# A change to a kernel

A Trainium2 kernel in Tile. Each change is traced through the code before it is run; then its result is given, and at the end why.

## The inputs

From the reference program:

~~~python
D_MODEL = 1024
BATCH = 1
SEQ = 128
DEPTH = 1
DEC_BATCH = 1
DEC_SEQ = 1024
PAST_LEN = 128
GRID_W = 64
RWKV_WIDTH = D_MODEL // 2
HEAD_SIZE = 64
RWKV_HEADS = RWKV_WIDTH // HEAD_SIZE
CONV_WIDTH = D_MODEL - RWKV_WIDTH
CONV_GROUPS = 8
DECAY_LORA = 64
AAA_LORA = 64
GATE_LORA = 128
D_FF = 4 * D_MODEL
RWKV_SPLITS = (RWKV_WIDTH, RWKV_WIDTH, RWKV_WIDTH, DECAY_LORA, DECAY_LORA, AAA_LORA, AAA_LORA, GATE_LORA)
RWKV_OFFSETS = [int(o) for o in np.cumsum(RWKV_SPLITS)[:-1]]
RWKV_COLS = int(sum(RWKV_SPLITS))
IN_COLS = RWKV_COLS + 3 * CONV_WIDTH
NORM_EPS = 1e-6
GN_EPS = HEAD_SIZE * 1e-5
kernel_name = "hybrid_rwkv7_shortconv_diffusion_step"
_first_inputs = setup_inputs
_narrow_inputs = setup_inputs
~~~

The reference program's inputs, by name, type and shape:

~~~text
x_prompt: float32 [1, 128, 1024]
x_sample: float32 [1, 1024, 1024]
c: float32 [1, 1024]
state_rwkv_fwd: float32 [1, 1, 8, 64, 64]
state_rwkv_bwd: float32 [1, 1, 8, 64, 64]
c_ctx: float32 [1024]
w_mod: float32 [1, 1024, 6144]
b_mod: float32 [1, 6144]
norm1_g: float32 [1, 1024]
w_in: float32 [1, 1024, 3456]
mu_shift: float32 [1, 1920]
w0_f: float32 [1, 512]
w_w2_f: float32 [1, 64, 512]
w0_b: float32 [1, 512]
w_w2_b: float32 [1, 64, 512]
a0_f: float32 [1, 512]
w_a2_f: float32 [1, 64, 512]
a0_b: float32 [1, 512]
w_a2_b: float32 [1, 64, 512]
w_g2: float32 [1, 128, 512]
k_k: float32 [1, 512]
k_a: float32 [1, 512]
r_k: float32 [1, 8, 64]
ln_x_w: float32 [1, 512]
ln_x_b: float32 [1, 512]
conv_w: float32 [1, 3, 512]
conv_gain: float32 [1, 512]
w_out: float32 [1, 1024, 1024]
norm2_g: float32 [1, 1024]
w_ff1: float32 [1, 1024, 4096]
w_ff2: float32 [1, 4096, 1024]
final_g: float32 [1024]
~~~

## The kernel

This version passes the check below. Parts that the changes do not touch are left out, as marked.

~~~python
from contextlib import ExitStack
import concourse.bass as bass
import concourse.tile as tile
from concourse import mybir
from concourse._compat import with_exitstack
F32 = mybir.dt.float32
F32R = mybir.dt.float32r
F16 = mybir.dt.float16
AF = mybir.ActivationFunctionType
ALU = mybir.AluOpType
PSUM = bass.MemoryType.PSUM
DRAM = bass.MemoryType.DRAM
D = 1024
KD = D // 128
NT = 1152
TT = NT // 128
C = 64
NCH = NT // C
DFF = 4096
KAPPA = 0.6065306597126334
NN = 3
NW = NT // NN
class Order:
    HOP = {("pe", "dve"): 205.0, ("pe", "act"): 205.0, ("dve", "pe"): 170.0, ("act", "pe"): 185.0,
           ("act", "dve"): 150.0, ("dve", "act"): 130.0, ("act", "pool"): 170.0, ("pool", "dve"): 80.0,
           ("dve", "pool"): 150.0, ("pool", "act"): 110.0, ("pool", "pe"): 150.0}
    SLACK = 60.0
    LOAD = 1290.0
    TICK, COLUMNS = 10240.0 / 3, 3000.0
    class Task:
        def __init__(self, od, prio, gen, need=1):
            self.gen, self.prio, self.need = gen, prio, need
            self.ops, self.cond, self.ready, self.eager = [], None, None, False
            self.at = 0.0
            od.count += 1
            self.n = od.count
    def __init__(self):
        self.free = {"pe": 0.0, "dve": 0.0, "act": 0.0, "pool": 0.0, "dma": 0.0}
        self.log = {}
        self.columns = {}
        self.table = None
        self.sub = 0.0
        self.cur = None
        self.count = 0
        self.tasks = []
        self.banks, self.refs, self.held = {}, {}, set()
    @staticmethod
    def box(ap):
        st = ap.ap[0][0]
        p0, f0 = (ap.offset // st, ap.offset % st) if st else (0, ap.offset)
        f1 = f0 + sum((n - 1) * s for s, n in ap.ap[1:]) + 1
        return ap.tensor.name, p0, p0 + ap.ap[0][1], f0, f1
    def room(self, ap):
        b = self.box(ap)
        return (b[0], 0, 128, 0, 1 << 20) if b[0] in self.banks else b
    def start(self, eng, bi, bo, pe=None):
        t = 0.0
        if pe:
            t = self.sub + pe[1] * (1 if self.warm(self.sub) else 2)
        for wr, bs in ((False, bi), (True, bo)):
            for nm, p0, p1, f0, f1 in bs:
                for q0, q1, g0, g1, te_, en, w in self.log.get(nm, ()):
                    if (wr or w or nm in self.banks) and p0 < q1 and q0 < p1 and f0 < g1 and g0 < f1 and en != eng:
                        t = max(t, te_ + self.HOP.get((en, eng), 70.0))
        return t
    def emit(self, opts, outs, ins, fn, tail=0.0, pe=None, table=None):
        op = (opts, [self.room(a) for a in outs], [self.room(a) for a in ins], fn, tail, pe, table,
              self.cur is not None and self.cur.eager)
        if self.cur is None:
            return self.issue(op, self.choose(op)[1])
        for b in op[1] + op[2]:
            if b[0] in self.refs:
                self.refs[b[0]] += 1
        self.cur.ops.append(op)
    def post(self, fn):
        if self.cur is None:
            fn()
        else:
            self.cur.ops.append((None, (), (), fn, 0.0, None, None, False))
    def choose(self, op, at=0.0):
        best = None
        for eng, dur in op[0]:
            t = max(self.free[eng], self.start(eng, op[2], op[1], op[5]), at)
            u = max(t, self.free[eng] + self.switch(op))
            if best is None or u + dur < best[2]:
                best = (t if op[7] else u, eng, u + dur)
        return best
    def switch(self, op):
        return self.LOAD if op[6] and op[6] != self.table else 0.0
    def warm(self, t):
        return self.columns.get(int(t / self.TICK) - 1, 0.0) >= self.COLUMNS
    def behind(self, target, grace):
        k = int(self.now / self.TICK)
        return self.columns.get(k, 0.0) < target * (self.now / self.TICK - k) - grace
    def idle(self):
        return not any(t.ops for t in self.tasks)
    def issue(self, op, eng, at=0.0):
        opts, bo, bi, fn, tail, pe, table, _ = op
        t = max(self.free[eng] + self.switch(op), self.start(eng, bi, bo, pe), at)
        self.table = table or self.table
        d = dict(opts)[eng]
        if pe:
            k = int(t / self.TICK)
            if not self.warm(t):
                d *= 2
            self.columns[k] = self.columns.get(k, 0.0) + pe[0]
            self.sub = t + d * (0.5 if pe[2] else 0.0)
        e = self.free[eng] = t + d
        for w, bs in ((False, bi), (True, bo)):
            for nm, p0, p1, f0, f1 in bs:
                l = self.log.setdefault(nm, [])
                l.append((p0, p1, f0, f1, e + tail, eng, w))
                if len(l) > 40:
                    del l[0]
        return fn(eng)
    def last(self, name):
        l = self.log.get(name)
        return max(e[4] for e in l) if l else 0.0
    def free_banks(self):
        return [n for n, r in self.refs.items() if not r and n not in self.held]
    def bank(self):
        fr = self.free_banks()
        assert fr, "no bank left"
        n = min(fr, key=self.last)
        if self.cur is not None:
            self.fresh.append(n)
            self.held.add(n)
        return self.banks[n]
    def wait(self, t):
        self.cur.at = max(self.cur.at, t)
    def spawn(self, *a):
        self.tasks.append(Order.Task(self, *a))
    def advance(self, t):
        self.cur, self.fresh = t, []
        try:
            t.cond = next(t.gen)
        except StopIteration:
            t.gen = None
        self.cur = None
        for n in self.fresh:
            self.held.discard(n)
        t.ready = None
    def run(self, tasks):
        for t in tasks:
            self.spawn(*t)
        self.now = 0.0
        while self.tasks:
            moved = True
            while moved:
                moved = False
                for t in sorted(self.tasks, key=lambda t: (t.prio, t.n)):
                    while True:
                        while t.ops and t.ops[0][0] is None:
                            t.ops.pop(0)[3]()
                            moved = True
                        if t.ops or t.gen is None:
                            break
                        if t.cond is not None and not t.cond():
                            break
                        if len(self.free_banks()) < t.need:
                            break
                        self.advance(t)
                        moved = True
                self.tasks = [t for t in self.tasks if t.ops or t.gen is not None]
            best = None
            for t in self.tasks:
                if not t.ops:
                    continue
                if t.ready is None:
                    t.ready = self.choose(t.ops[0], t.at)
                s, eng, _ = t.ready
                if s < self.free[eng]:
                    t.ready = self.choose(t.ops[0], t.at)
            cand = [t for t in self.tasks if t.ops]
            if not cand:
                assert not self.tasks, "no task can go on"
                break
            f = min(cand, key=lambda t: (t.ready[0], t.prio, t.n))
            s0, eng = f.ready[0], f.ready[1]
            t = min((t for t in cand if t.ready[1] == eng and t.ready[0] <= s0 + self.SLACK),
                    key=lambda t: (t.prio, t.ready[0], t.n))
            r = self.choose(t.ops[0], t.at)
            if r != t.ready:
                t.ready = r
                if r[1] != eng or r[0] > s0 + self.SLACK:
                    continue
            op = t.ops.pop(0)
            for b in op[1] + op[2]:
                if b[0] in self.refs:
                    self.refs[b[0]] -= 1
            self.now = r[0]
            self.issue(op, r[1], t.at)
            t.ready, t.at = None, t.at if t.ops else 0.0
# ... lines 194 to 201 left out
):
    nc = tc.nc
    te, ve, se, ge, sy = nc.tensor, nc.vector, nc.scalar, nc.gpsimd, nc.sync
    od = Order()
    def size(ap):
        n = 1
        for _, c in ap.ap[1:]:
            n *= c
        return n
    def in_psum(ap):
        return ap.space == PSUM
    def aps(*xs):
        return [x for x in xs if isinstance(x, bass.AP)]
    def act(out, in_, func=AF.Copy, **kw):
        x = aps(kw.get("scale"), kw.get("bias"))
        d = (52 if in_psum(in_) else 94) + 47 * len(x) + size(in_) / 1.2
        od.emit([("act", d)], [out] + aps(kw.get("accum_out")), [in_] + x,
                lambda e: se.activation(out=out, in_=in_, func=func, **kw),
                table={AF.Ln: "ln", AF.Exp: "exp", AF.Tanh: "exp"}.get(func))
    def engines(eng, d):
        return [(e, d[e]) for e in ((eng,) if isinstance(eng, str) else eng)]
    ENG = {"dve": ve, "act": se, "pool": ge}
    def tt(out, a, b, op, eng="dve"):
        n = size(out)
        eng = ("dve", "pool") if eng == "any" else eng
        od.emit(engines(eng, {"dve": 69 + n * 1.04, "pool": 150 + n * 2.1}), [out], [a, b],
                lambda e: ENG[e].tensor_tensor(out=out, in0=a, in1=b, op=op))
    def tsc(out, a, s1, op0, s2=None, op1=None, eng="dve"):
        n, x = size(out), aps(s1, s2)
        d = {"dve": 69 + 61 * len(x) + n * (1.04 if in_psum(a) or in_psum(out) else 0.52),
             "pool": 260 + n * 3.4}
        def fn(e):
            if op1 is None:
                return ENG[e].tensor_scalar(out=out, in0=a, scalar1=s1, scalar2=None, op0=op0)
            return ENG[e].tensor_scalar(out=out, in0=a, scalar1=s1, scalar2=s2, op0=op0, op1=op1)
        od.emit(engines(eng, d), [out], [a] + x, fn)
    def stt(out, a, s, b, op0, op1):
        od.emit([("dve", 69 + size(out) * 1.04 + 61 * len(aps(s)))], [out], [a, b] + aps(s),
                lambda e: ve.scalar_tensor_tensor(out=out, in0=a, scalar=s, in1=b, op0=op0, op1=op1))
    def cp(out, in_, eng=("dve", "act")):
        n = size(out)
        d = {"dve": 69 + n * (1.04 if in_psum(in_) else 0.52), "act": (52 if in_psum(in_) else 94) + n / 1.2,
             "pool": 150 + n * 2.1}
        od.emit(engines(eng, d), [out], [in_],
                lambda e: se.activation(out=out, in_=in_, func=AF.Copy) if e == "act"
                else ENG[e].tensor_copy(out=out, in_=in_))
    def mul(out, in_, s):
        n = size(out)
        d = {"dve": 130 + n * (1.04 if in_psum(in_) else 0.52), "act": (99 if in_psum(in_) else 141) + n / 1.2}
        od.emit(engines(("dve", "act"), d), [out], [in_, s],
                lambda e: se.activation(out=out, in_=in_, func=AF.Copy, scale=s) if e == "act"
                else ve.tensor_scalar(out=out, in0=in_, scalar1=s, scalar2=None, op0=ALU.mult))
    def lin(out, in_, s, b, eng=("dve", "act")):
        n = size(out)
        d = {"dve": 191 + n * (1.04 if in_psum(in_) else 0.52), "act": (146 if in_psum(in_) else 188) + n / 1.2}
        od.emit(engines(eng, d), [out], [in_, s, b],
                lambda e: se.activation(out=out, in_=in_, func=AF.Identity, scale=s, bias=b) if e == "act"
                else ve.tensor_scalar(out=out, in0=in_, scalar1=s, scalar2=b, op0=ALU.mult, op1=ALU.add))
    def scan(out, a, b):
        od.emit([("dve", 80 + size(out) * 1.04)], [out], [a, b],
                lambda e: ve.tensor_tensor_scan(out=out, data0=a, data1=b, initial=0.0, op0=ALU.mult, op1=ALU.add))
    def fill(out, v):
        od.emit([("pool", 80 + size(out) * 0.9)], [out], [], lambda e: ge.memset(out, v))
    def pe_op(out, lhsT, rhs, fn):
        n, m = size(rhs), size(lhsT)
        f32 = lhsT.dtype == F32
        ldw = (m / 1.2 if lhsT.dtype != F16 else 20.0) + 5.0
        part = n * (2 if f32 else 1) / 2.4
        d = (part + max(part, ldw) if f32 else max(part, 26.0)) + 2.0
        if f32 and m == 64:
            d = max(80.0, 0.75 * d)
        elif f32 and m == 32:
            d /= 4
        cols = n * m * lhsT.ap[0][1] / 16384.0 * (4 if f32 else 1)
        od.emit([("pe", d)], [out], [lhsT, rhs], fn, 0.0, (cols, ldw, f32))
    def mm(out, lhsT, rhs, start=True, stop=True, **kw):
        pe_op(out, lhsT, rhs, lambda e: te.matmul(out, lhsT=lhsT, rhs=rhs, start=start, stop=stop, **kw))
    def tr(out, in_, identity):
        pe_op(out, in_, identity, lambda e: te.transpose(out=out, in_=in_, identity=identity))
    def dma(out, in_):
        n = size(out) * 4 * out.ap[0][1]
        od.emit([("dma", max(480.0, n / 350.0))], [out], [in_], lambda e: sy.dma_start(out=out, in_=in_), 1900.0)
    def split(src, hi, lo, eng="dve"):
        cp(hi, src)
        tt(lo, src, hi.bitcast(F32), ALU.subtract, eng)
    const = ctx.enter_context(tc.tile_pool(name="const", bufs=1))
    l_pool = ctx.enter_context(ExitStack())
    lp = l_pool.enter_context(tc.tile_pool(name="lora", bufs=1, side="right"))
    dram = ctx.enter_context(tc.tile_pool(name="dram", bufs=1, space=DRAM))
    p1 = ctx.enter_context(tc.tile_pool(name="p1", bufs=1))
    raws = [p1.tile([128, KD, 128], F32, name=f"raw{i}") for i in range(2)]
    w2s = [p1.tile([128, 2, KD, 128], F32R, name=f"w2_{i}") for i in range(2)]
    h_pool = ctx.enter_context(ExitStack())
    hT = h_pool.enter_context(tc.tile_pool(name="hT", bufs=1)).tile([128, 2, KD, NT], F32R, name="hT")
    q_pool = ctx.enter_context(ExitStack())
    hp = q_pool.enter_context(tc.tile_pool(name="hp", bufs=1))
    bon_d = dram.tile([4, 128, NT], F32, name="bon_d")
    qr_d = dram.tile([4, 2, 128, NCH, 2 * C], F32, name="qr_d")
    kb_d = dram.tile([4, 2, 128, NCH, 2 * C], F32, name="kb_d")
    v_d = dram.tile([4, 128, NCH, C], F32, name="v_d")
    o_d = dram.tile([8, 128, NT], F32, name="o_d")
    x1_d = dram.tile([TT, 128, D], F32, name="x1_d")
    gate_d = dram.tile([2, 2, D], F32, name="gate_d")
    def x_rows(i):
        return x_prompt[0] if i == 0 else x_sample[0, (i - 1) * 128:i * 128, :]
    def y_rows(i):
        return y_prompt[0] if i == 0 else y_sample[0, (i - 1) * 128:i * 128, :]
    HALF = ((0, slice(0, 64)), (1, slice(64, 128)))
    psum = ctx.enter_context(ExitStack())
    banks = psum.enter_context(tc.tile_pool(name="banks", bufs=1, space=PSUM))
    psum.enter_context(tc.manual_schedule())
    bank_t = [banks.tile([128, 512], F32, name=f"bank{i}") for i in range(8)]
    for b in bank_t:
        nm = od.box(b)[0]
        od.banks[nm], od.refs[nm] = b, 0
    def ps_get(shape, dt=F32):
        b = od.bank()
        n = 1
        for x in shape[1:]:
            n *= x
        v = (b if dt == F32 else b.bitcast(dt))[:, 0:n]
        if len(shape) == 3:
            v = v.rearrange("p (a b) -> p a b", b=shape[2])
        elif len(shape) == 4:
            v = v.rearrange("p (a b c) -> p a b c", b=shape[2], c=shape[3])
        return v
    def flag(f, *a):
        od.post(lambda: f(*a))
    def mark(d, key, v=True):
        od.post(lambda: d.__setitem__(key, v))
    def count(d, key=0):
        od.post(lambda: d.__setitem__(key, (d.get(key, 0) if isinstance(d, dict) else d[key]) + 1))
    def hold(ps):
        b = od.box(ps)[0]
        od.fresh.remove(b)
        return b
    def free(b):
        flag(od.held.discard, b)
    def part(state, end):
        while not end():
            if state[1] is not None:
                yield lambda: end() or state[1]()
                if not state[1]():
                    return
            try:
                state[1] = next(state[0])
            except StopIteration:
                return
            yield
    ident = const.tile([128, 128], F32, name="ident")
    ge.memset(ident, 1.0)
    ge.affine_select(out=ident, in_=ident, pattern=[[-1, 128]], compare_op=ALU.is_equal,
                     fill=0.0, base=0, channel_multiplier=1)
    sc_t = const.tile([128, KD, 32], F32, name="sc")
    fill(sc_t, 0.0)
    sc = sc_t[:, :, 0:2]
    sel = const.tile([128, 2], F32, name="sel")
    ge.tensor_tensor(out=sel, in0=ident[:, 0:2], in1=ident[:, 32:34], op=ALU.add)
    for i in (64, 96):
        ge.tensor_tensor(out=sel, in0=sel, in1=ident[:, i:i + 2], op=ALU.add)
    eps = const.tile([128, 3], F32, name="eps")
# ... lines 363 to 365 left out
    ident16 = const.tile([128, 128], F16, name="ident16")
    nident16 = const.tile([128, 128], F16, name="nident16")
    eye16 = lp.tile([128, C], F16, name="eye16")
    ones_blk = hp.tile([128, 128], F32, name="ones_blk")
    mean_blk = lp.tile([128, 128], F32, name="mean_blk")
    ones_full = const.tile([128, 128], F32, name="ones_full")
    scan_m = hp.tile([128, 6, C + 1], F32, name="scan_m")
    wmask = lp.tile([128, 2, 128], F32, name="wmask")
    lmask = lp.tile([128, 2, 6, C], F16, name="lmask")
    def aff(t, pattern, op, v, base, cm):
        od.emit([("pool", 200 + size(t) * 2.1)], [t], [t],
                lambda e: ge.affine_select(out=t, in_=t, pattern=pattern, compare_op=op, fill=v, base=base,
                                           channel_multiplier=cm))
    def mask_task():
        fill(ones_blk, 0.0)
        fill(ones_blk[0:64, 0:64], 1.0)
        fill(ones_blk[64:128, 64:128], 1.0)
        fill(scan_m, 1.0)
        fill(scan_m[:, :, 0:1], 0.0)
        cp(ident16, ident, ("pool",))
        tsc(nident16, ident, -1.0, ALU.mult, eng="pool")
        for h, p in HALF:
            cp(eye16[p], ident[p, p], ("pool",))
        tsc(mean_blk, ones_blk, 1.0 / 64, ALU.mult, eng="pool")
        fill(ones_full, 1.0)
        fill(wmask, 1.0)
        fill(lmask, 0.0)
        yield
        for h, p in HALF:
            for d in range(2):
                sg = 1 if d == 0 else -1
                aff(wmask[p, d, 0:64], [[sg, 64]], ALU.is_gt, 0.0, 0, -sg)
                aff(wmask[p, d, 64:128], [[sg, 64]], ALU.is_ge, 0.0, 0, -sg)
                for l in range(6):
                    k = 1 << l
                    n, m = C // (2 * k), lmask[p, d, l, :]
                    v = m.rearrange("p (n two k) -> p n two k", two=2, k=k)[:, :, d, :]
                    off = k if d == 0 else 0
                    fill(v, -1.0)
                    aff(v, [[-2 * k, n], [0, k]], ALU.is_ge, 0.0, -off, 1)
                    aff(v, [[2 * k, n], [0, k]], ALU.is_ge, 0.0, off + k - 1, -1)
                    aff(m, [[-1, 64]], ALU.not_equal, 1.0, 0, 1)
                    yield
    prm = const.tile([128, 160], F32, name="prm")
    rows = {}
    groups = [[("c", c_lat, 8), ("cctx", c_ctx.unsqueeze(0), 8), ("n1", norm1_g, 8), ("bm", b_mod, 48)],
              [("mu", mu_shift, 15), ("w0_f", w0_f, 4), ("w0_b", w0_b, 4), ("a0_f", a0_f, 4),
               ("a0_b", a0_b, 4), ("kk", k_k, 4), ("ka", k_a, 4), ("lnw", ln_x_w, 4), ("lnb", ln_x_b, 4),
               ("gain", conv_gain, 4), ("n2", norm2_g, 8), ("rk", r_k, 4), ("cw", conv_w, 12)]]
    n0 = 0
    for grp in groups:
        for nm, ap, n in grp:
            rows[nm] = n0
            n0 += n
    def par(nm, i):
        return prm[:, rows[nm] + i:rows[nm] + i + 1]
    der = const.tile([128, 72], F32, name="der")
    modc = const.tile([128, 48, 2], F32, name="modc")
    s1 = const.tile([128, KD, 2], F32, name="s1")
    s2 = const.tile([128, KD, 2], F32, name="s2")
    lw_w = hp.tile([128, 512], F32, name="lw_w")
    lw_a = hp.tile([128, 512], F32, name="lw_a")
    lw_g = lp.tile([128, 512], F32, name="lw_g")
    zin = lp.tile([128, 4, 2, C], F32, name="zin")
    th_w = hp.tile([128, NT], F32, name="th_w")
    al_s = hp.tile([128, NT], F32, name="al_s")
    sg_s = lp.tile([128, NT], F32, name="sg_s")
    def dcol(i):
        return der[:, i:i + 1]
# ... lines 435 to 437 left out
    for i in range(4):
        blocks += [19 + i, 23 + i, 15 + i]
    nsplit, nproj = [0], [0]
    ready = {}
    def w_cols(w, b, n=1):
        return w[0, :, b * 128:(b + n) * 128].rearrange("(k p) c -> p k c", p=128)
    def split_task():
        for i in range(2):
            dma(raws[i], w_in[0, :, blocks[i] * 128:(blocks[i] + 1) * 128].rearrange("(k p) c -> p k c", p=128))
        for i, cb in enumerate(blocks):
            if i >= 2:
                yield lambda: nproj[0] >= i - 1
            w2, raw = w2s[i % 2], raws[i % 2]
            for q in range(4):
                sl = slice(2 * q, 2 * q + 2)
                act(w2[:, 0, sl], raw[:, sl])
                tt(w2[:, 1, sl], raw[:, sl], w2[:, 0, sl].bitcast(F32), ALU.subtract, "any")
            count(nsplit)
            if i + 2 < len(blocks):
                c2 = blocks[i + 2]
                dma(raw, w_in[0, :, c2 * 128:(c2 + 1) * 128].rearrange("(k p) c -> p k c", p=128))
    def mod_rows(wm, R, b0, nb):
        ps = ps_get([128, nb * 128])
        for k in range(KD):
            g = slice(32 * (k % 4), 32 * (k % 4) + 32)
            mm(ps[g], sc_t[:, k, :], wm[:, k, 0:nb * 128], k < 4, k >= 4)
        cp(R[:, 0:nb * 128], ps)
        yield
        ps = ps_get([128, nb, 2])
        for b in range(nb):
            mm(ps[:, b, :], R[:, b * 128:(b + 1) * 128], sel)
        r = rows["bm"] + b0
        tt(modc[:, b0:b0 + nb, :], ps, prm[:, r:r + nb].unsqueeze(2).to_broadcast([128, nb, 2]), ALU.add)
        yield
    with tc.tile_pool(name="p0w", bufs=1) as pw, tc.tile_pool(name="p0", bufs=1) as p0:
        wms = [pw.tile([128, KD, 256], F32, name=f"wm{i}") for i in range(4)]
        R0 = [pw.tile([128, 256], F32, name=f"R{i}") for i in range(2)]
        xs_t = [p0.tile([128, D], F32, name=f"xt{i}") for i in range(TT)]
        junk = hT[:, 1, KD - 1, 0:D]
        h32s = [p0.tile([128, 512], F32, name=f"h32_{i}") for i in range(3)]
        prs = [p0.tile([128, 128], F32, name=f"pr{i}") for i in range(2)]
        zs = p0.tile([128, 4, 2, C], F32, name="zs")
        ss = p0.tile([128, 2, 16], F32, name="ss")
        def par_task(g):
            r = 0
            for nm, ap, n in groups[g]:
                src = {"rk": "o (n h) q -> (o n) (h q)", "cw": "o t (n q) -> (o t n) q"}.get(nm, "o (n q) -> (o n) q")
                src = ap.rearrange(src, h=2) if nm == "rk" else ap.rearrange(src, q=128)
                dma(prs[g][r:r + n, :], src)
                r += n
            yield
            ps = ps_get([128, 128])
            tr(ps[:, 0:r], prs[g][0:r], ident[0:r, 0:r])
            r0 = rows[groups[g][0][0]]
            cp(prm[:, r0:r0 + r], ps[:, 0:r], "dve")
            if g == 0:
                for w, nm in ((0, "c"), (1, "cctx")):
                    cv = prm[:, rows[nm]:rows[nm] + 8]
                    t = der[:, 50:58] if w == 0 else der[:, 42:50]
                    act(t, cv, AF.Tanh, scale=0.5)
                    tsc(t, t, 0.5, ALU.mult, 0.5, ALU.add)
                    tt(sc[:, :, w], t, cv, ALU.mult)
                mark(ready, "sc")
            else:
                yield lambda: "sc" in ready
                r0 = rows["mu"]
                tsc(der[:, 0:15], prm[:, r0:r0 + 15], -1.0, ALU.mult, 1.0, ALU.add)
                tsc(der[:, 15:30], prm[:, r0:r0 + 15], 0.5, ALU.mult)
                r0 = rows["w0_f"]
                tsc(der[:, 30:46], prm[:, r0:r0 + 16], 0.5, ALU.mult)
                r0 = rows["ka"]
                tsc(der[:, 58:62], prm[:, r0:r0 + 4], 0.5, ALU.mult)
                tsc(der[:, 62:66], prm[:, r0:r0 + 4], -0.5, ALU.mult, 1.0, ALU.add)
                for t, f, b in ((lw_w, w_w2_f, w_w2_b), (lw_a, w_a2_f, w_a2_b)):
                    dma(t[0:64], f[0])
                    dma(t[64:128], b[0])
                dma(lw_g, w_g2[0])
        def zin_task():
            for d, st in ((0, st_f), (1, st_b)):
                dma(zs[:, :, d, :], st[0, 0].rearrange("(j h) v k -> (h v) j k", h=2))
            yield
            ps = ps_get([128, 4, 2, C])
            for j in range(4):
                for d in range(2):
                    for h, p in HALF:
                        mm(ps[p, j, d, :], zs[p, j, d, :], ident[p, p])
            cp(zin, ps)
        def x_task():
            for i in range(TT):
                dma(xs_t[i], x_rows(i))
            for a, b in ((0, 5), (5, 9)):
                for i in range(a, b):
                    act(junk, xs_t[i], AF.Square, accum_out=ss[:, 0, i:i + 1])
                act(ss[:, 1, a:b], ss[:, 0, a:b], AF.Ln, scale=1.0 / D, bias=eps[:, 2:3])
                act(ss[:, 1, a:b], ss[:, 1, a:b], AF.Exp, scale=-0.5)
                for i in range(a, b):
                    tsc(xs_t[i], xs_t[i], ss[:, 1, i:i + 1], ALU.mult, eng=("dve", "pool"))
                    mark(ready, ("x", i))
                yield
        def mod_in_task():
            order = [b for q in range(4) for b in (2 * q, 8 + 2 * q)]
            for i in range(4):
                dma(wms[i], w_cols(w_mod, order[i], 2))
            yield lambda: "sc" in ready
            r = rows["n1"]
            for i, b in enumerate(order):
                yield from mod_rows(wms[i % 4], R0[i % 2], b, 2)
                if i + 4 < 8:
                    dma(wms[i % 4], w_cols(w_mod, order[i + 4], 2))
                if b >= 8:
                    k = b - 8
                    n1b = prm[:, r + k:r + k + 2].unsqueeze(2).to_broadcast([128, 2, 2])
                    stt(s1[:, k:k + 2, :], modc[:, b:b + 2, :], 1.0, n1b, ALU.add, ALU.mult)
                    mark(ready, ("s1", k))
                    mark(ready, ("s1", k + 1))
        def h_task(i0):
            h32 = h32s[i0]
            steps = [(k, lo, hi) for k in range(KD) for lo, hi in ((1, 5), (5, 9), (0, 1))]
            for k, lo, hi in steps[i0::3]:
                w, n = (1 if lo == 0 else 0), (hi - lo) * 128
                yield lambda: all(("x", i) in ready for i in range(lo, hi))
                ps = ps_get([128, 512])
                bank = hold(ps)
                for i in range(lo, hi):
                    tr(ps[:, (i - lo) * 128:(i - lo + 1) * 128], xs_t[i][:, k * 128:(k + 1) * 128], ident)
                yield lambda: ("s1", k) in ready
                lin(h32[:, 0:n], ps[:, 0:n], s1[:, k, w:w + 1], modc[:, k, w:w + 1])
                free(bank)
                sl = slice(lo * 128, hi * 128)
                cp(hT[:, 0, k, sl], h32[:, 0:n])
                tt(hT[:, 1, k, sl], h32[:, 0:n], hT[:, 0, k, sl].bitcast(F32), ALU.subtract, "any")
        sp = [split_task(), None]
        od.run([(0, par_task(0)), (1, x_task()), (1, mod_in_task()), (2, h_task(0)), (2, h_task(1)), (2, h_task(2)),
                (3, par_task(1)), (3, part(sp, lambda: nsplit[0] >= 2)), (4, mask_task()), (5, zin_task())])
    gm = lp.tile([128, 8, 2, NCH], F32, name="gm")
    eH = lp.tile([128, 8, NCH - 1], F32, name="eH")
    GROUPS = (1, 2, 0)
    TILES = [i for g in GROUPS for i in ((1, 2, 0) if g == 0 else range(3 * g, 3 * g + 3))]
    fs, ctx_f = q_pool, ctx.enter_context(ExitStack())
    if True:
        fw = fs.enter_context(tc.tile_pool(name="fw", bufs=1))
        wms = [fw.tile([128, KD, 128], F32, name=f"wm{i}") for i in range(2)]
        R1 = fw.tile([128, 128], F32, name="R1")
        gc, gr = fw.tile([128, 32], F32, name="gc"), fw.tile([32, 128], F32, name="gr")
        fz = fs.enter_context(tc.tile_pool(name="fz", bufs=1))
        def pads(pool, a, b, c):
            zp0[:] = [pool.tile([128, 130 + 4 * 66], F32, name=f"zp0_{i}") for i in range(a)]
            zpn[:] = [pool.tile([128, 6 * 66], F32, name=f"zpn_{i}") for i in range(b)]
            for z in zp0 + zpn:
                fill(z, 0.0)
            tmp[:] = [pool.tile([128, 6 * 66], F32, name=f"tmp{i}") for i in range(c)]
        zp0, zpn, tmp, zi, ti = [], [], [], [0, 0], [0]
        pads(fz, 2, 3, 3)
        def tl(name, shape, n, pool=None):
            return [(pool or fr).tile(shape, F32, name=f"{name}{i}") for i in range(n)]
        r_g, k_g = tl("r_g", [128, NW], 4, fz), tl("k_g", [128, NW], 4, fz)
        fr = fs.enter_context(tc.tile_pool(name="fr", bufs=1))
# ... lines 595 to 608 left out
        def pad(n, bufs=None):
            a, b = (zp0, zpn) if bufs is None else bufs
            if n == 0:
                z = a[zi[0] % len(a)]
                zi[0] += 1
                lat = z[:, 130:].rearrange("p (r q) -> p r q", q=66)
                return z, [(z[:, 1:129], z[:, 0:128], z[:, 2:130], slice(0, 128), None),
                           (lat[:, :, 1:65], lat[:, :, 0:64], lat[:, :, 2:66], slice(128, NW), 4)]
            z = b[zi[1] % len(b)]
            zi[1] += 1
            lat = z.rearrange("p (r q) -> p r q", q=66)
            return z, [(lat[:, :, 1:65], lat[:, :, 0:64], lat[:, :, 2:66], slice(0, NW), 6)]
        def rsh(ap, q):
            return ap if q is None else ap.rearrange("p (r q) -> p r q", q=64)
        def temp():
            ti[0] += 1
            return tmp[ti[0] % len(tmp)]
        def shifted(cb, n, ps, out, leave):
            z, views = pad(n)
            for v, _, _, sl, q in views:
                cp(v, rsh(ps[:, sl], q))
            leave()
            t, s = temp(), temp()
            for v, pv, nx, sl, q in views:
                tsc(rsh(t[:, sl], q), v, dcol(cb), ALU.mult)
                tt(rsh(s[:, sl], q), pv, nx, ALU.add, "any")
            stt(out, s[:, 0:NW], dcol(15 + cb), t[:, 0:NW], ALU.mult, ALU.add)
# ... lines 636 to 681 left out
        TARGET, GRACE, LAG = 4400.0, 800.0, 0.0
        takes, ntake, nlast, due, PACE = [], [0], [0], [0.0], [0.0]
        def proj_task(part):
            for i, cb in part:
                yield lambda: nsplit[0] > i
                w2 = w2s[i % 2]
                for n in range(NN):
                    if cb < 12:
                        w, j = cb // 4, cb % 4
                        if 3 * j + n >= 4:
                            q = 3 * j + n - 4
                            yield lambda: ("rkv"[w], q) in done
                    yield lambda: len(takes) < (3 if i == 15 else 2)
                    ps = ps_get([128, NW])
                    bank = hold(ps)
                    m = 0
                    for k in range(KD):
                        due[0] += PACE[0]
                        if PACE[0]:
                            yield lambda: od.now >= due[0] - 300.0 or od.behind(TARGET, GRACE) or od.idle()
                            if od.now >= due[0] - 300.0:
                                od.wait(due[0])
                        due[0] = max(due[0], od.now - LAG)
                        for a, b in ((0, 0), (0, 1), (1, 0)):
                            mm(ps, w2[:, a, k, :], hT[:, b, k, n * NW:(n + 1) * NW], m == 0, m == 3 * KD - 1)
                            m += 1
                    if i == len(blocks) - 1:
                        count(nlast)
                    if n == NN - 1:
                        count(nproj)
                    flag(takes.append, (cb, n, ps, bank))
                    yield
        def take_task(n):
            for _ in range(n):
                yield lambda: len(takes) > 0
                cb, g, ps, bank = takes.pop(0)
                take(cb, g, ps, lambda: free(bank))
                if cb >= 15:
                    count(ntake)
        kk_done, kd_done, kk_used = {}, {}, {}
        def kk_task():
            for j in range(4):
                for g in range(NN):
                    gs = slice(g * NW, (g + 1) * NW)
                    yield lambda: ("k", j, g) in got and (j == 0 or kk_used.get((j - 1, g), 0) == 2)
                    act(kk_j[:, gs], k_g[(3 * j + g) % 4], AF.Square, scale=par("kk", j))
                    ps = ps_get([128, NW])
                    mm(ps, ones_blk, kk_j[:, gs])
                    cp(kk_j[:, gs], ps)
                yield
                act(kk_j, kk_j, AF.Ln, bias=eps[:, 0:1])
                act(kk_j, kk_j, AF.Exp, scale=-0.5)
                tsc(kk_j, kk_j, 0.5, ALU.mult)
                for g in range(NN):
                    gs = slice(g * NW, (g + 1) * NW)
                    stt(kk_j[:, gs], k_g[(3 * j + g) % 4], par("kk", j), kk_j[:, gs], ALU.mult, ALU.mult)
                    mark(kk_done, (j, g))
                yield
        used = {}
        def use(q, *kinds):
            def f():
                for k in kinds:
                    used[k, q] = used.get((k, q), 0) + 1
                    if used[k, q] == {"r": 3, "k": 2, "v": 1}[k]:
                        done[k, q] = True
            od.post(f)
        def front_task(d):
            pd = slice(64 * d, 64 * d + 64)
            xh, P, Ep, En = xh_g[d], P_g[d], Ep_g[d], En_g[d]
            a, kd = a_g[d], kd_g[d]
            def v3(t):
                return t.rearrange("p (c t) -> p c t", t=C)
            for j in range(4):
                cols = slice(128 * j, 128 * j + 128)
                for g in range(NN):
                    gs = slice(g * NW, (g + 1) * NW)
                    q = 3 * j + g
                    r, k = r_g[q % 4], k_g[q % 4]
                    yield lambda: ("k", j, g) in got
                    ps = ps_get([128, NW])
                    mm(ps, lw_w[pd, cols], th_w[pd, gs])
                    act(xh[:, :, 1:65], ps.rearrange("p (c t) -> p c t", t=C), AF.Tanh,
                        scale=0.5, bias=dcol(30 + 4 * d + j))
                    tsc(xh[:, :, 1:65], xh[:, :, 1:65], 0.5, ALU.mult, 0.5, ALU.add)
                    fill(xh[:, :, 0:1], 0.0)
                    yield
                    ps = ps_get([128, NW])
                    mm(ps, lw_a[pd, cols], al_s[pd, gs])
                    act(a, ps, AF.Tanh, scale=0.5, bias=dcol(38 + 4 * d + j))
                    fl = "p c t -> p (c t)"
                    scan(P.rearrange(fl), scan_m.rearrange(fl), xh.rearrange(fl))
                    tt(xh, P, P[:, :, 32:33].to_broadcast([128, 6, C + 1]), ALU.subtract, "any")
                    act(Ep, xh, AF.Exp, scale=-KAPPA)
                    act(En, xh, AF.Exp, scale=KAPPA)
                    yield lambda: q < 1 or ("kd", q - 1) in done
                    tsc(kd, a, dcol(58 + j), ALU.mult, dcol(62 + j), ALU.add)
                    tt(kd, kd, k, ALU.mult, "any")
                    mark(kd_done, (j, g, d))
                    cp(gm[:, 2 * j + d, 0, 6 * g:6 * g + 6], Ep[:, :, 64], "act")
                    cp(gm[:, 2 * j + d, 1, 6 * g:6 * g + 6], En[:, :, 0], "act")
                    if d == 0:
                        eq, er, es = Ep[:, :, 0:64], Ep[:, :, 1:65], En[:, :, 1:65]
                    else:
                        eq, er, es = En[:, :, 1:65], En[:, :, 0:64], Ep[:, :, 0:64]
                    yield lambda: ("r", j, g) in got and (j, g) in kk_done
                    qr, kb = qr_g[d], kb_g[d]
                    stt(a, a, 1.0, kk_j[:, gs], ALU.add, ALU.mult)
                    tt(qr[:, :, 1, :], v3(r), er, ALU.mult, "any")
                    stt(qr[:, :, 0, :], v3(kk_j[:, gs]), 2.0, eq, ALU.mult, ALU.mult)
                    count(kk_used, (j, g))
                    for h, p in HALF:
                        tt(kb[p, :, 1 - h, :], v3(kd)[p], es[p], ALU.mult, "any")
                        tt(kb[p, :, h, :], v3(a)[p], es[p], ALU.mult, "any")
                    use(q, "r", "k")
                    cs = slice(6 * g, 6 * g + 6)
                    dma(qr_d[j, d, :, cs, :], qr.rearrange("p c a t -> p c (a t)"))
                    dma(kb_d[j, d, :, cs, :], kb.rearrange("p c a t -> p c (a t)"))
                e = gm[:, 2 * j + d]
                tt(eH[:, 2 * j + d, :], e[:, 0, 0:NCH - 1], e[:, 1, 1:NCH], ALU.mult)
        def value_task():
            for j in range(4):
                for g in range(NN):
                    gs = slice(g * NW, (g + 1) * NW)
                    q = 3 * j + g
                    yield lambda: (j, g, 0) in kd_done and (j, g, 1) in kd_done
                    t = bt_g[0]
                    tt(t, kd_g[0], kd_g[1], ALU.add, "any")
                    mark(done, ("kd", q))
                    yield lambda: ("r", j, g) in got
                    stt(t, r_g[q % 4], par("rk", j), t, ALU.mult, ALU.mult)
                    use(q, "r")
                    yield lambda: ("v", j, g) in got
                    v, vt = v_g[q % 4], vt_g[0]
                    for w0, n in ((0, 4), (4, 3)):
                        ps = ps_get([128, 4, 128])
                        for i in range(n):
                            tr(ps[:, i, :], v[:, 64 * (w0 + i):64 * (w0 + i) + 128], ident)
                        n0 = min(n, 6 - w0)
                        cp(vt[64:128, w0:w0 + n0, :], ps[64:128, 0:n0, 0:64])
                        b0 = 1 if w0 == 0 else 0
                        cp(vt[0:64, w0 + b0 - 1:w0 + n - 1, :], ps[0:64, b0:n, 64:128])
                        yield
                    ps = ps_get([128, NW])
                    mm(ps, ones_blk, t)
                    tt(t, ps, v[:, 64:64 + NW], ALU.mult)
                    use(q, "v")
                    dma(v_d[j, :, 6 * g:6 * g + 6, :], vt)
                    dma(bon_d[j, :, gs], t)
        def mod_task():
            order = list(range(16, 48))
            for i in range(2):
                dma(wms[i], w_cols(w_mod, order[i]))
            for i, b in enumerate(order):
                yield
                yield from mod_rows(wms[i % 2], R1, b, 1)
                if i + 2 < len(order):
                    dma(wms[i % 2], w_cols(w_mod, order[i + 2]))
            for g, b in ((0, 16), (1, 40)):
                cp(gc[:, 16 * g:16 * g + 16].rearrange("p (w b) -> p w b", b=8),
                   modc[:, b:b + 8, :].rearrange("p b w -> p w b"))
            yield
            ps = ps_get([128, 128])[0:32]
            tr(ps, gc, ident)
            cp(gr, ps)
            dma(gate_d.rearrange("g w (b q) -> (g w b) q", q=128), gr)
            r = rows["n2"]
            n2b = prm[:, r:r + 8].unsqueeze(2).to_broadcast([128, 8, 2])
            stt(s2, modc[:, 32:40, :], 1.0, n2b, ALU.add, ALU.mult)
        numbered = list(enumerate(blocks))
        od.run([(0, part(sp, lambda: nsplit[0] >= 16)), (1, front_task(0)), (1, front_task(1)), (0, kk_task()),
                (2, value_task(), 2), (3, proj_task(numbered[:15]), 2), (9, proj_task(numbered[15:16]), 4), (1, take_task(45), 0), (2, mod_task(), 2)])
        fs.close()
        sqs = h_pool.enter_context(tc.tile_pool(name="sqs", bufs=1)).tile([128, NT], F32, name="sqs")
        cf = ctx_f.enter_context(tc.tile_pool(name="cf", bufs=1))
        rb = ctx_f.enter_context(tc.tile_pool(name="rb", bufs=1))
        pads(cf, 1, 2, 1)
        cs_c = [cf.tile([128, 6 * 66], F32, name=f"cs{i}") for i in range(3)]
        oc_g = [cf.tile([128, NW], F32, name=f"oc{i}") for i in range(2)]
        NSLOT, NWORK, NLOAD, NB, PACE2 = 7, 4, 2, 2, 2250.0
        class Box:
            pass
        def sb(name, shape, dt=F32):
            return rb.tile(shape, dt, name=name)
# ... lines 865 to 870 left out
        for i in range(NSLOT):
            S = Box()
# ... lines 873 to 880 left out
        for i in range(NWORK):
            W = Box()
# ... lines 883 to 891 left out
        PACE[0] = PACE2
        py = [b for b in bank_t if od.box(b)[0] not in od.held][:2]
        for b in py:
            od.held.add(od.box(b)[0])
# ... lines 896 to 905 left out
        def load_task():
            for j, d, c0 in queue:
                yield lambda: len(slots) > 0 and len(bks) > 0
                Q = Box()
                Q.d, Q.c0, Q.done, Q.n, Q.rest = d, c0, [0], nq[0], False
# ... lines 911 to 922 left out
        def prep_worker(W):
            while True:
                yield lambda: len(loaded) > 0 or not more[0]
                if not loaded:
                    return
                Q = loaded.pop(0)
                more[0] -= 1
                od.cur.prio = 1 + 1e-3 * Q.n
                yield from prep_task(W, Q)
# ... lines 932 to 949 left out
        ANY = ("dve", "act", "pool")
        def prep_task(W, Q):
            S, bk, d = Q.S, Q.bk, Q.d
            X = S.X
            G, F, at, Al, P16, Fh = W.G, W.F, W.at, W.Al, W.P16, W.Fh
            def bc(t, n, p=slice(0, 128)):
                return t.unsqueeze(1).to_broadcast([p.stop - p.start, NB, n])
            def each(f):
                for i in range(NB):
                    for h, p in HALF:
                        f(p, i)
# ... lines 961 to 1023 left out
        def chain_step(j, d, c, psY, yi, kind):
            Q = Qs[j, d, c]
            i = c - Q.c0
            S = Q.S
            X, UV = S.X, S.UV
# ... lines 1029 to 1081 left out
        def chain_task(d):
            for j in range(4):
# ... lines 1084 to 1088 left out
                for c0 in range(0, NCH, NB):
# ... lines 1090 to 1092 left out
                    Q = Qs[j, d, first]
# ... lines 1094 to 1145 left out
        def finish_worker(g):
            for j in range(4):
                od.cur.eager = j == 3
                yield from finish_task(j, g, f1_g[g])
        def conv_norm_task():
            od.cur.eager = True
            for n in range(NN):
                sl = slice(n * NW, (n + 1) * NW)
                yield lambda: ntake[0] > 33 + n
                ps = ps_get([128, NW])
                mm(ps, ones_full, sqs[:, sl])
                act(sqs[:, sl], ps, AF.Ln, scale=1.0 / 512, bias=eps[:, 2:3])
                act(sqs[:, sl], sqs[:, sl], AF.Exp, scale=-0.5)
                mark(ready, ("rs", n))
        def wo_task():
            g0 = rows["gain"]
            gain = prm[:, g0:g0 + 4].unsqueeze(2).to_broadcast([128, 4, 128])
            yield lambda: nsplit[0] == len(blocks)
            for c in range(KD):
                raw, sl = raws[c % 2], slice(c * 128, (c + 1) * 128)
                dma(raw, w_cols(w_out, c))
                yield lambda: nlast[0] > c // 3
                tt(raw[:, 4:8], raw[:, 4:8], gain, ALU.mult, "any")
                split(raw, hT[:, 0, :, sl], hT[:, 1, :, sl], "any")
            mark(ready, "wo")
# ... lines 1171 to 1188 left out
        def o3_task():
            for x, i in enumerate(TILES):
                sl = slice(i * 128, (i + 1) * 128)
                o32, o2 = raws[x % 2], o2s[x % 3]
                yield lambda: ("o", x) in ready and ("fin", 3, i // 3) in ready
                dma(o32[:, 3], o_d[3, :, sl])
                split(o32[:, 3], o2[:, 0, 3], o2[:, 1, 3], "any")
                mark(ready, ("o3", x))
# ... lines 1197 to 1210 left out
        EARLY = 3
# ... lines 1212 to 1222 left out
    h2 = h2_pool.enter_context(tc.tile_pool(name="h2p", bufs=1, side="right")).tile([128, 2, KD, NT], F32R, name="h2")
# ... lines 1224 to 1227 left out
    NG = group_of[-1] + 1
    w2_f = []
    def w2_buf(m):
        return w1_f[(m + 1) % 2].rearrange("p a k c -> p a (k c)") if m == NB1 - 1 else w2_f[m % 3]
# ... lines 1232 to 1264 left out
    AHEAD = [3]
    fp_s, ff1_s = [ffw_task(), None], [ff1_task(), None]
    with tc.tile_pool(name="p3", bufs=1) as p3:
        def tl3(name, shape, n, dt=F32):
            return [p3.tile(shape, dt, name=f"{name}{i}") for i in range(n)]
        mxs, xts, h3s = tl3("mx", [128, D], 2), tl3("x3", [128, D], 2), tl3("h3", [128, 4, 128], 2)
        ss3 = tl3("ss", [128, 2], 2)
        ga = p3.tile([128, D], F32, name="ga")
# ... lines 1273 to 1311 left out
    fa = ctx.enter_context(tc.tile_pool(name="fa", bufs=1))
    raw_f.append(fa.tile([128, D], F32, name="rf"))
    w2_f += [fa.tile([128, 2, D], F32R, name=f"w2f{i}") for i in range(3)]
    rls = [fa.tile([128, NW], F32, name=f"rl{i}") for i in range(2)]
    f1_f = [fa.tile([128, 2, NT], F32R, name=f"f1f{i}") for i in range(4)]
    fb = ctx.enter_context(tc.tile_pool(name="fb", bufs=1))
    sf = fb.tile([128, 2, 16], F32, name="sf")
    facc = fb.tile([128, TT, D], F32, name="facc")
    f2q = []
    f1done = {}
    def f1_task():
        for x in range(NB1 * NN):
            yield lambda: len(f1q) > 0
            m, n, ps, bank = f1q.pop(0)
            AHEAD[0] = 2
            rl, f1, sl = rls[x % 2], f1_f[m % 4], slice(n * NW, (n + 1) * NW)
            act(rl, ps, AF.Relu)
            free(bank)
            tt(rl, rl, rl, ALU.mult)
            cp(f1[:, 0, sl], rl)
            tt(f1[:, 1, sl], rl, f1[:, 0, sl].bitcast(F32), ALU.subtract, "any")
            mark(f1done, (m, n))
# ... lines 1334 to 1352 left out
    def f2_task():
        for x in range(NG * TT * 2):
            yield lambda: len(f2q) > 0
            g, i, n, ps, bank = f2q.pop(0)
            fs = facc[:, i, n * 512:(n + 1) * 512]
            if g == 0:
                act(fs, ps)
            else:
                tt(fs, ps, fs, ALU.add)
            free(bank)
            count(f2n)
    late = []
    def y_load_task():
        yield lambda: nff1[0] == NB1
        h2_pool.close()
        lt = ctx.enter_context(tc.tile_pool(name="late", bufs=1, side="right"))
        late[:] = [lt.tile([128, D], F32, name=f"late{i}") for i in range(12)]
        for w in range(2):
            dma(late[9 + w], gate_d[1, w:w + 1, :].to_broadcast([128, D]))
        dma(late[11], final_g.unsqueeze(0).to_broadcast([128, D]))
        for x, i in enumerate(TILES):
            dma(late[x], x1_d[i])
        mark(f1done, "late")
# ... lines 1376 to 1395 left out
_INS = ['x_prompt', 'x_sample', 'c', 'state_rwkv_fwd', 'state_rwkv_bwd', 'c_ctx', 'w_mod', 'b_mod',
# ... lines 1397 to 1399 left out
_OUTS = [((1, 128, 1024), 'float32'), ((1, 1024, 1024), 'float32'),
         ((1, 1, 8, 64, 64), 'float32'), ((1, 1, 8, 64, 64), 'float32')]
def kernel(**inputs):
# ... lines 1403 to 1409 left out
    for name in _INS:
        a = _np.ascontiguousarray(inputs[name])
        arrays[f"in_{name}_dram"] = a
        args.append(nc.dram_tensor(f"in_{name}_dram", a.shape, _mybir.dt.from_np(a.dtype), kind="ExternalInput").ap())
    for i, (shape, dtype) in enumerate(_OUTS):
        dt = _mybir.dt.from_np(_np.dtype(dtype))
        args.append(nc.dram_tensor(f"out_{i}_dram", shape, dt, kind="ExternalOutput").ap())
# ... lines 1417 to 1422 left out
~~~

## The check

Each version is built for the chip and then run in the instruction-level simulator with its race detector on. The run must end, and the outputs must be finite and agree with the reference within bounds. A version can fail by a data race, a semaphore race, a deadlock, NaN or inf, wrong values, a read of memory that it has not written, or a refusal by the build. The simulator fills memory that was never written with NaN and refuses most reads of bytes that still belong to an earlier tile. Tile gives a tile its slot at its first write; tiles of one tag take their slots in the order in which the code first writes them, while other ready work may be reordered; a deadlock over slots is found when the kernel is built. The race detector takes semaphore waits and drains, with what follows from them, as order. Queue order serves between TensorE's matmuls and transposes, except in the row-tile case below; on another engine it does not order a compute instruction's write after an earlier compute instruction's read, whatever the distance. It also counts as data races, when nothing orders them, two engines on one PSUM bank and 32-partition quadrant, reads included; two matmuls from different row tiles of one tiling mode into one bank and quadrant; and two Pool instructions in which different Q7 cores both read or both write the same 16 partitions, the cores being counted from each operand's start partition. A wait on an engine's compute instruction covers its earlier compute instructions. Most reads of SBUF or PSUM bytes last written under another tensor's name are refused, padding included.

## Change 1, to the kernel above

~~~diff
--- before.py
+++ after.py
@@ -92,6 +92,10 @@
     def behind(self, target, grace):
         k = int(self.now / self.TICK)
         return self.columns.get(k, 0.0) < target * (self.now / self.TICK - k) - grace
+    def lack(self, target, grace):
+        k = int(self.now / self.TICK)
+        f = (self.columns.get(k, 0.0) + grace) / target
+        return (k + f if f < 1.0 else k + 1 + grace / target) * self.TICK
     def idle(self):
         return not any(t.ops for t in self.tasks)
     def issue(self, op, eng, at=0.0):
@@ -262,22 +266,22 @@
                 lambda e: ve.tensor_tensor_scan(out=out, data0=a, data1=b, initial=0.0, op0=ALU.mult, op1=ALU.add))
     def fill(out, v):
         od.emit([("pool", 80 + size(out) * 0.9)], [out], [], lambda e: ge.memset(out, v))
-    def pe_op(out, lhsT, rhs, fn):
+    def pe_op(out, lhsT, rhs, fn, parts=2):
         n, m = size(rhs), size(lhsT)
-        f32 = lhsT.dtype == F32
+        f32 = lhsT.dtype == F32 and parts == 2
         ldw = (m / 1.2 if lhsT.dtype != F16 else 20.0) + 5.0
-        part = n * (2 if f32 else 1) / 2.4
+        part = n * (2 if lhsT.dtype == F32 else 1) / 2.4
         d = (part + max(part, ldw) if f32 else max(part, 26.0)) + 2.0
         if f32 and m == 64:
             d = max(80.0, 0.75 * d)
         elif f32 and m == 32:
             d /= 4
-        cols = n * m * lhsT.ap[0][1] / 16384.0 * (4 if f32 else 1)
+        cols = n * m * lhsT.ap[0][1] / 16384.0 * (2 * parts if lhsT.dtype == F32 else 1)
         od.emit([("pe", d)], [out], [lhsT, rhs], fn, 0.0, (cols, ldw, f32))
     def mm(out, lhsT, rhs, start=True, stop=True, **kw):
         pe_op(out, lhsT, rhs, lambda e: te.matmul(out, lhsT=lhsT, rhs=rhs, start=start, stop=stop, **kw))
     def tr(out, in_, identity):
-        pe_op(out, in_, identity, lambda e: te.transpose(out=out, in_=in_, identity=identity))
+        pe_op(out, in_, identity, lambda e: te.transpose(out=out, in_=in_, identity=identity), 1)
     def dma(out, in_):
         n = size(out) * 4 * out.ap[0][1]
         od.emit([("dma", max(480.0, n / 350.0))], [out], [in_], lambda e: sy.dma_start(out=out, in_=in_), 1900.0)
@@ -348,6 +352,16 @@
             except StopIteration:
                 return
             yield
+    def warm_task(end):
+        yield lambda: "eye" in ready and ("x", 0) in ready
+        ps = ps_get([128, 2, 128])
+        bank = hold(ps)
+        while not end():
+            od.wait(od.lack(WARM, 600.0))
+            mm(ps, ident16, ident16.unsqueeze(1).to_broadcast([128, 2, 128]))
+            yield
+        free(bank)
+    WARM = 4000.0
     ident = const.tile([128, 128], F32, name="ident")
     ge.memset(ident, 1.0)
     ge.affine_select(out=ident, in_=ident, pattern=[[-1, 128]], compare_op=ALU.is_equal,
@@ -386,6 +400,7 @@
         tsc(nident16, ident, -1.0, ALU.mult, eng="pool")
         for h, p in HALF:
             cp(eye16[p], ident[p, p], ("pool",))
+        mark(ready, "eye")
         tsc(mean_blk, ones_blk, 1.0 / 64, ALU.mult, eng="pool")
         fill(ones_full, 1.0)
         fill(wmask, 1.0)
@@ -453,6 +468,7 @@
                 act(w2[:, 0, sl], raw[:, sl])
                 tt(w2[:, 1, sl], raw[:, sl], w2[:, 0, sl].bitcast(F32), ALU.subtract, "any")
             count(nsplit)
+            yield
             if i + 2 < len(blocks):
                 c2 = blocks[i + 2]
                 dma(raw, w_in[0, :, c2 * 128:(c2 + 1) * 128].rearrange("(k p) c -> p k c", p=128))
@@ -550,6 +566,7 @@
                     stt(s1[:, k:k + 2, :], modc[:, b:b + 2, :], 1.0, n1b, ALU.add, ALU.mult)
                     mark(ready, ("s1", k))
                     mark(ready, ("s1", k + 1))
+        hdone = [0]
         def h_task(i0):
             h32 = h32s[i0]
             steps = [(k, lo, hi) for k in range(KD) for lo, hi in ((1, 5), (5, 9), (0, 1))]
@@ -566,9 +583,10 @@
                 sl = slice(lo * 128, hi * 128)
                 cp(hT[:, 0, k, sl], h32[:, 0:n])
                 tt(hT[:, 1, k, sl], h32[:, 0:n], hT[:, 0, k, sl].bitcast(F32), ALU.subtract, "any")
+            count(hdone)
         sp = [split_task(), None]
         od.run([(0, par_task(0)), (1, x_task()), (1, mod_in_task()), (2, h_task(0)), (2, h_task(1)), (2, h_task(2)),
-                (3, par_task(1)), (3, part(sp, lambda: nsplit[0] >= 2)), (4, mask_task()), (5, zin_task())])
+                (3, par_task(1)), (3, part(sp, lambda: nsplit[0] >= 2)), (4, mask_task()), (5, zin_task()), (9, warm_task(lambda: hdone[0] == 3))])
     gm = lp.tile([128, 8, 2, NCH], F32, name="gm")
     eH = lp.tile([128, 8, NCH - 1], F32, name="eH")
     GROUPS = (1, 2, 0)
@@ -849,7 +867,7 @@
             stt(s2, modc[:, 32:40, :], 1.0, n2b, ALU.add, ALU.mult)
         numbered = list(enumerate(blocks))
         od.run([(0, part(sp, lambda: nsplit[0] >= 16)), (1, front_task(0)), (1, front_task(1)), (0, kk_task()),
-                (2, value_task(), 2), (3, proj_task(numbered[:15]), 2), (9, proj_task(numbered[15:16]), 4), (1, take_task(45), 0), (2, mod_task(), 2)])
+                (2, value_task(), 2), (3, proj_task(numbered[:15]), 2), (9, proj_task(numbered[15:16]), 4), (1, take_task(45), 0), (2, mod_task(), 2), (9, warm_task(lambda: nproj[0] >= 2))])
         fs.close()
         sqs = h_pool.enter_context(tc.tile_pool(name="sqs", bufs=1)).tile([128, NT], F32, name="sqs")
         cf = ctx_f.enter_context(tc.tile_pool(name="cf", bufs=1))
~~~

### Trace

1. The hunks in order.
 - `Order.lack`: a Python time estimate; touches no buffer.
 - `pe_op(..., parts=2)`: cost fields `f32`, `part`, `cols`; `tr` passes `1`. Only modelled costs, hence emission order and the choice of engine and bank, change.
 - `warm_task`, `WARM`: one PSUM bank held, matmuls of `ident16` [128,128] F16 into `ps` [128,2,128] F32.
 - `mark(ready, "eye")` in `mask_task`.
 - A bare `yield` in `split_task` between `count(nsplit)` and the next `dma(raw, ...)`.
 - `hdone = [0]`, and `count(hdone)` at the end of each `h_task`.
 - `warm_task` appended to the first two `od.run` lists, priority 9, default `need=1`.

2. Names and Python scope. `warm_task` is defined before `ready` and `WARM` are bound, but both are locals of the enclosing function and are bound before the generator runs. `hdone` is bound before `od.run`. `count` on a list takes `d[key] + 1` with key 0, so three `h_task` ends give 3. The key `"eye"` collides with none of the printed keys ("sc", "wo", tuples).

3. Who writes `ident16` before the matmul reads it? `cp(ident16, ident, ("pool",))` precedes the mark in the same task. `mark` is a posted op, popped only once it stands at the head of `t.ops`, after the copy has been issued. The warm task's first condition is `"eye" in ready and ("x", 0) in ready`. The copy is therefore traced before any warm matmul, and Tile's read-after-write tracking supplies the Pool-to-TensorE wait.

4. Operand legality. The stationary operand is 128x128 F16. The moving operand `ident16.unsqueeze(1).to_broadcast([128, 2, 128])` has dim 0 stepping one row, then a step-0 dim of 2, then 128: 256 columns, under 512. The output is fp32, 256 x 4 = 1024 bytes, inside one 2 KiB bank, as the Trainium skill's PSUM page requires of a matmul. Both inputs are F16. `box` adds `(2-1)*0` for the broadcast dim, and `size` gives 256. Nothing here to refuse.

5. Bank handling. `ps_get` calls `od.bank()`, which appends the name to `fresh` and adds it to `held`. `hold(ps)` in the same advance removes it from `fresh`, so the loop `for n in self.fresh` does not discard it. `free(bank)` posts the discard after the loop; the generator then ends, and the inner `while t.ops and t.ops[0][0] is None` pops the post in the same run. By the line `py = [b for b in bank_t if ... not in od.held][:2]` the bank is free again.

6. PSUM conflicts. Can another engine touch the warm bank while it is held? `free_banks` excludes held names, so no task receives it. Earlier readers of that bank were issued before (`refs` is 0), and Tile's same-tensor bank tracking makes the first warm matmul wait for them. Successive warm matmuls are TensorE after TensorE, where queue order serves. Each has `start=True`, so no accumulation state carries over.

7. Handing the bank on: no read separates the last warm matmul from the next user. The next user starts with a TensorE write. If that is `mm(ps, lw_w[pd, cols], th_w[pd, gs])` with 64 rows, is that a clash of row tiles? The warm matmul uses all 128 rows, so the pair is not two row tiles of one tiling mode, which is the case named as a conflict. The Trainium skill's TensorE page also states that matmuls start and complete in program order. `bank()` further takes the free bank with the smallest `last`, so a just-freed bank is picked after the others. A later reader waits on its own matmul, which covers the earlier ones.

8. Does the warm loop end, and can it starve others? At now = 0 with columns 0, `lack` gives f = 600/4000 = 0.15, so 512. Each matmul adds 256*128*128/16384 = 256 columns, raising f by 0.064. After about 14 in one tick f reaches 1 and the wait moves to (k + 1.15)*TICK. The scheduler finds the smallest ready time and, among the tasks on that engine ready within `SLACK` of it, takes the lowest `prio`, so priority 9 yields to real work ready by then, and each warm op moves `free["pe"]` onward. Real tasks keep finite ready times and go on. `end()` is re-read after each op: `hdone[0] == 3`, then `nproj[0] >= 2`.

9. Second run: `now` restarts at 0 while `free` does not. `lack` may return an early time, but `choose` takes the maximum with `free["pe"]`. The effect is an early first matmul; issuing it brings `now` up to its ready time.

10. Can one fewer bank stall a task? In run one the three `h_task` hold one bank each; `par`, `zin` and `mod` take one per advance, and with the warm bank that stays within 8. In run two, `proj_task` needs 2: two banks in `takes`, one under projection and one warm leave four, shared by tasks whose ops free them on issue. `proj_task(numbered[15:16])` needs 4, but only passes `nsplit[0] > 15`; the split of block 15 waits on `nproj[0] >= 14`, long after the warm bank is released at 2. The assert in `bank()` is guarded by `need`.

11. The `yield` in `split_task`. Run one: block 0 is split, the count makes `nsplit` 1, `part` yields; resumed, `dma(raws[0])` loads block 2, block 1 is split, `nsplit` is 2, and `part` ends before the load of block 3. Run two starts with `state[1]` None: `next` emits the load of block 3 into `raws[1]`, then yields `nproj[0] >= 1` for block 2. Block 3 is read by the split at i = 3, after its load in the same generator. No load is skipped or doubled.

12. Middle and last. At i = 15 the second run ends at `nsplit` 16 with the load of block 17 still to come; it is the first thing the generator does when resumed, before i = 16. The third run's list is left out, but the old generator was resumed there too. At the last blocks `i + 2 < len(blocks)` is false, so `wo_task`, which waits `nsplit[0] == len(blocks)`, meets no late load into `raws`.

13. Reordering by the new transpose cost. Does a printed task depend on time rather than a flag? `junk = hT[:, 1, KD - 1, 0:D]` is written by `x_task`, while `h_task` at k = 7 writes part of that row gated by `("s1", 7)`. That mark follows the last of eight 1 MiB weight loads, far after the nine x squares, so the order stands with wide margin. In the remaining printed tasks, data passed between tasks of one run is gated by flags, `proj_task`'s pacing by `od.now` only adding delay, and semaphores come from Tile in the emitted order.

14. Forecast. No step found a fault. The riskiest new access is the never-read warm matmul in a shared bank, closed by `hold`/`free` and TensorE program order. What remains is the altered emission order in the left-out tasks (`take`, `prep_task`, `chain_task`). The version is expected to pass.

Verdict before the run: it passes the check (chance of passing: 90 in 100).

### Result

The version passed the check.

## Why change 1 passed

A near version read memory that it had not written, or went out of bounds:

~~~text
RuntimeError: Attempt to read data for sbuf tensor ident16_110 (id: 15) accessed memory that's uninitialized
~~~

From that version to this one:

~~~diff
--- before.py
+++ after.py
@@ -354,5 +354,5 @@
             yield
     def warm_task(end):
-        yield
+        yield lambda: "eye" in ready and ("x", 0) in ready
         ps = ps_get([128, 2, 128])
         bank = hold(ps)
@@ -401,4 +401,5 @@
         for h, p in HALF:
             cp(eye16[p], ident[p, p], ("pool",))
+        mark(ready, "eye")
         tsc(mean_blk, ones_blk, 1.0 / 64, ALU.mult, eng="pool")
         fill(ones_full, 1.0)
~~~

The riskiest addition is `mm(ps, ident16, ident16.unsqueeze(1).to_broadcast([128, 2, 128]))`. It reads a constant that another task, `mask_task`, writes on Pool with `cp(ident16, ident, ("pool",))`. Tile derives waits from the accesses in the order the code emits them, and here `Order.run` picks that order. `start` looks only at accesses already logged, so it cannot hold a read back for a write not yet issued.

The near version began `warm_task` with a bare `yield`. By the cost model, `lack` puts its first matmul near 512. Before the copy `mask_task` emits Pool fills of `ones_blk` (195 and twice 138), of `scan_m`'s 390 columns (431) and of its six leading columns (85), about 987 in all. The warm matmul was therefore emitted first, with no write to wait for, and the message reports `ident16_110` as uninitialized. The message names the tensor but not the reader; no other task in the first `od.run` list reads `ident16`, so the reader is the warm matmul.

In this version `mark(ready, "eye")` follows the copies in the task's list of ops and runs only after they are issued. `yield lambda: "eye" in ready and ("x", 0) in ready` holds the first matmul until then, and Tile adds the Pool-to-TensorE wait. The rule comes from the code and the message.

On a chip. No chip run of this version is shown, and a pass in the simulator leaves that open.

The trace in hindsight. Step 3 decided it: it asked who writes `ident16` first and closed that with the posted mark, which is exactly what the near version lacked.

Step 10 has a false detail: "two banks in `takes`, one under projection". `len(takes) < 2` is tested before the bank is taken, so at most one is in `takes` while another is projected; the third can be one already popped and not yet freed. The total of three stands.

Step 13 closed the `junk` overlap by modelled time alone: the `(1, 5)` and `(0, 1)` steps have no flag on x squares 5 to 8. Steps 12 and 14 left the third run and `take`, `prep_task` and `chain_task` open. The pass settles these for the simulator only.

To carry over. When a task is added to a kernel whose own scheduler chooses the emission order, check for each constant it reads that another task of the same `od.run` writes that a flag posted after the write gates its first read, because Tile can order a read only after a write already emitted.
